# Reordered tail of the encoder block: the w_out, second-norm and final-norm schedule across PE, ACT and DVE, with a fused Newton step and an earlier weight split in the last head

A Trainium2 kernel in raw Bass, reviewed for correctness before it was run.

## The reference

~~~python
import math
import jax, jax.numpy as jnp
from jax import lax
import numpy as np
D_MODEL = 1024
BATCH = 1
SEQ = 512
DEPTH = 1
N_HEADS = 8
QK_NOPE_DIM = 64
QK_ROPE_DIM = 32
QK_DIM = QK_NOPE_DIM + QK_ROPE_DIM
V_HEAD_DIM = 64
Q_LORA_RANK = 256
KV_LORA_RANK = 128
ROPE_THETA = 10000.0
Q_BLOCK = 128
ATTN_WIDTH = N_HEADS * V_HEAD_DIM
LRU_WIDTH = 512
LRU_BLOCKS = 4
LRU_BLOCK_DIM = LRU_WIDTH // LRU_BLOCKS
CONV_WIDTH = 4
CONV_LEFT = 2
LRU_C = 8.0
N_DIRS = 2
N_BRANCHES = 2
D_FF = -(-8 * D_MODEL // (3 * 256)) * 256
NORM_EPS = 1e-6
C_QA = Q_LORA_RANK
C_KVA = C_QA + KV_LORA_RANK
C_KR = C_KVA + QK_ROPE_DIM
C_LX = C_KR + LRU_WIDTH
C_LY = C_LX + LRU_WIDTH
D_IN = C_LY + N_BRANCHES * D_MODEL
kernel_name = 'hybrid_mla_rglru_encoder'
def rmsnorm(x, g):
    xf = x.astype(jnp.float32)
    y = xf * lax.rsqrt(jnp.mean(xf * xf, axis=-1, keepdims=True) + NORM_EPS)
    return (y * g.astype(jnp.float32)).astype(x.dtype)
def rope_tables(seq):
    pos = jnp.arange(seq, dtype=jnp.float32)
    inv_freq = 1.0 / (ROPE_THETA ** (jnp.arange(0, QK_ROPE_DIM, 2, dtype=jnp.float32) / QK_ROPE_DIM))
    ang = pos[:, None] * inv_freq[None, :]
    return jnp.cos(ang), jnp.sin(ang)
def apply_rope(x, cos, sin):
    x1, x2 = jnp.split(x, 2, axis=-1)
    cos = cos.astype(x.dtype)
    sin = sin.astype(x.dtype)
    return jnp.concatenate([x1 * cos - x2 * sin, x2 * cos + x1 * sin], axis=-1)
def mla_mixer(q_a, kv_a, k_rope_raw, q_a_norm_g, w_q_b, kv_a_norm_g, w_kv_b):
    b, s, _ = q_a.shape
    cos, sin = rope_tables(s)
    q = (rmsnorm(q_a, q_a_norm_g) @ w_q_b).reshape(b, s, N_HEADS, QK_DIM)
    q_nope, q_rope = q[..., :QK_NOPE_DIM], q[..., QK_NOPE_DIM:]
    q_rope = apply_rope(q_rope, cos[:, None, :], sin[:, None, :])
    kv = (rmsnorm(kv_a, kv_a_norm_g) @ w_kv_b).reshape(b, s, N_HEADS, QK_NOPE_DIM + V_HEAD_DIM)
    k_nope, v = kv[..., :QK_NOPE_DIM], kv[..., QK_NOPE_DIM:]
    k_rope = apply_rope(k_rope_raw, cos, sin)
    q = jnp.concatenate([q_nope, q_rope], axis=-1)
    k = jnp.concatenate([k_nope, jnp.broadcast_to(k_rope[:, :, None, :], (b, s, N_HEADS, QK_ROPE_DIM))], axis=-1)
    scale = QK_DIM ** -0.5
    n_blk = s // Q_BLOCK
    q_blocks = q.reshape(b, n_blk, Q_BLOCK, N_HEADS, QK_DIM).transpose(1, 0, 2, 3, 4)
    def attend(qb):
        sc = jnp.einsum('bqhd,bkhd->bhqk', qb, k).astype(jnp.float32) * scale
        p = jax.nn.softmax(sc, axis=-1).astype(v.dtype)
        return jnp.einsum('bhqk,bkhd->bqhd', p, v)
    o = lax.map(attend, q_blocks)
    return o.transpose(1, 0, 2, 3, 4).reshape(b, s, ATTN_WIDTH)
def _lin_combine(left, right):
    a1, b1 = left
    a2, b2 = right
    return a1 * a2, a2 * b1 + b2
def rglru_bidir(xl, conv_w, conv_b, w_r, b_r, w_i, b_i, lam):
    b, s, w = xl.shape
    xp = jnp.pad(xl, ((0, 0), (CONV_LEFT, CONV_WIDTH - 1 - CONV_LEFT), (0, 0)))
    xc = sum(xp[:, j:j + s, :] * conv_w[j] for j in range(CONV_WIDTH)) + conv_b
    xb = xc.reshape(b, s, LRU_BLOCKS, LRU_BLOCK_DIM)
    r = jax.nn.sigmoid((jnp.einsum('bsnc,rncd->rbsnd', xb, w_r) + b_r[:, None, None]).astype(jnp.float32))
    i = jax.nn.sigmoid((jnp.einsum('bsnc,rncd->rbsnd', xb, w_i) + b_i[:, None, None]).astype(jnp.float32))
    r = r.reshape(N_DIRS, b, s, w)
    i = i.reshape(N_DIRS, b, s, w)
    log_a = -LRU_C * r * jax.nn.softplus(-lam.astype(jnp.float32))[:, None, None, :]
    a = jnp.exp(log_a)
    mult = jnp.sqrt(-jnp.expm1(2.0 * log_a))
    u = i * xc.astype(jnp.float32)[None] * mult
    _, h_fwd = lax.associative_scan(_lin_combine, (a[0], u[0]), axis=1)
    _, h_bwd = lax.associative_scan(_lin_combine, (a[1], u[1]), axis=1, reverse=True)
    return (h_fwd + h_bwd).astype(xl.dtype)
def setup_inputs(seed: int = 0) -> dict:
    key = jax.random.key(seed)
    ks = jax.random.split(key, 24)
    f32 = jnp.float32
    L = DEPTH
    def nrm(k, shape, fan_in):
        return jax.random.normal(k, shape, f32) * (fan_in ** -0.5)
    def gain(k, shape):
        return jnp.ones(shape, f32) + 0.01 * jax.random.normal(k, shape, f32)
    u = jax.random.uniform(ks[14], (L, N_DIRS, LRU_WIDTH), f32, 0.9, 0.999)
    a0 = u ** (1.0 / LRU_C)
    lru_lambda = jnp.log(a0) - jnp.log1p(-a0)
    return {
        'x': jax.random.normal(ks[0], (BATCH, SEQ, D_MODEL), f32),
        'norm1_g': gain(ks[1], (L, D_MODEL)),
        'w_in': nrm(ks[2], (L, D_MODEL, D_IN), D_MODEL),
        'q_a_norm_g': gain(ks[3], (L, Q_LORA_RANK)),
        'w_q_b': nrm(ks[4], (L, Q_LORA_RANK, N_HEADS * QK_DIM), Q_LORA_RANK),
        'kv_a_norm_g': gain(ks[5], (L, KV_LORA_RANK)),
        'w_kv_b': nrm(ks[6], (L, KV_LORA_RANK, N_HEADS * (QK_NOPE_DIM + V_HEAD_DIM)), KV_LORA_RANK),
        'w_o_attn': nrm(ks[7], (L, ATTN_WIDTH, D_MODEL), ATTN_WIDTH),
        'conv_w': nrm(ks[8], (L, CONV_WIDTH, LRU_WIDTH), CONV_WIDTH),
        'conv_b': 0.1 * jax.random.normal(ks[9], (L, LRU_WIDTH), f32),
        'w_rgate': nrm(ks[10], (L, N_DIRS, LRU_BLOCKS, LRU_BLOCK_DIM, LRU_BLOCK_DIM), LRU_BLOCK_DIM),
        'b_rgate': 0.1 * jax.random.normal(ks[11], (L, N_DIRS, LRU_BLOCKS, LRU_BLOCK_DIM), f32),
        'w_igate': nrm(ks[12], (L, N_DIRS, LRU_BLOCKS, LRU_BLOCK_DIM, LRU_BLOCK_DIM), LRU_BLOCK_DIM),
        'b_igate': 0.1 * jax.random.normal(ks[13], (L, N_DIRS, LRU_BLOCKS, LRU_BLOCK_DIM), f32),
        'lru_lambda': lru_lambda,
        'w_o_lru': nrm(ks[15], (L, LRU_WIDTH, D_MODEL), LRU_WIDTH),
        'w_out': nrm(ks[16], (L, D_MODEL, D_MODEL), D_MODEL),
        'norm2_g': gain(ks[17], (L, D_MODEL)),
        'w_ffn_gate': nrm(ks[18], (L, D_MODEL, D_FF), D_MODEL),
        'w_ffn_up': nrm(ks[19], (L, D_MODEL, D_FF), D_MODEL),
        'w_ffn_down': nrm(ks[20], (L, D_FF, D_MODEL), D_FF),
        'final_g': gain(ks[21], (D_MODEL,)),
    }
def reference(x, norm1_g, w_in, q_a_norm_g, w_q_b, kv_a_norm_g, w_kv_b, w_o_attn,
              conv_w, conv_b, w_rgate, b_rgate, w_igate, b_igate, lru_lambda, w_o_lru,
              w_out, norm2_g, w_ffn_gate, w_ffn_up, w_ffn_down, final_g):
    for l in range(DEPTH):
        h = rmsnorm(x, norm1_g[l])
        proj = h @ w_in[l]
        q_a = proj[..., :C_QA]
        kv_a = proj[..., C_QA:C_KVA]
        k_rope_raw = proj[..., C_KVA:C_KR]
        lru_x = proj[..., C_KR:C_LX]
        lru_y = proj[..., C_LX:C_LY]
        gate_logits = proj[..., C_LY:]
        attn = mla_mixer(q_a, kv_a, k_rope_raw, q_a_norm_g[l], w_q_b[l], kv_a_norm_g[l], w_kv_b[l]) @ w_o_attn[l]
        rec = rglru_bidir(lru_x, conv_w[l], conv_b[l], w_rgate[l], b_rgate[l], w_igate[l], b_igate[l], lru_lambda[l])
        rec = (jax.nn.gelu(lru_y) * rec) @ w_o_lru[l]
        gates = jax.nn.sigmoid(gate_logits.astype(jnp.float32)).astype(x.dtype)
        g_attn = gates[..., :D_MODEL]
        g_rec = gates[..., D_MODEL:]
        merged = g_attn * attn + g_rec * rec
        x = x + merged @ w_out[l]
        h2 = rmsnorm(x, norm2_g[l])
        x = x + (jax.nn.silu(h2 @ w_ffn_gate[l]) * (h2 @ w_ffn_up[l])) @ w_ffn_down[l]
    return rmsnorm(x, final_g)
_drawn_inputs = setup_inputs
def setup_inputs(seed=0):
    import zlib
    import numpy as np
    out = dict(_drawn_inputs(seed))
    spreads = {}
    factors = {'norm1_g': 8.0,
     'q_a_norm_g': 30.83,
     'kv_a_norm_g': 27.721,
     'b_rgate': 7.751,
     'b_igate': 3.865,
     'norm2_g': 39.557,
     'final_g': 30.215}
    for name, (base, spread) in spreads.items():
        noise = np.random.default_rng([zlib.crc32(name.encode()), seed]).standard_normal(out[name].shape)
        drawn = base * np.exp(spread * noise) if base else spread * noise
        out[name] = __import__('jax').numpy.asarray(drawn.astype(out[name].dtype))
    for name, factor in factors.items():
        out[name] = (out[name] * factor).astype(out[name].dtype)
    return out
~~~

## The kernel before

This version passed the check below.

Parts that the change does not touch are left out, as marked.

~~~python
from contextlib import ExitStack
import numpy as np
import concourse.bass as bass
from concourse import mybir
P = 128
ALU = mybir.AluOpType
ACT = mybir.ActivationFunctionType
AX_X = mybir.AxisListType.X
F32 = mybir.dt.float32
F32R = mybir.dt.float32r
D = 1024
SEQ = 512
KD = D // P
NT = SEQ // P
HEADS, NOPE, ROPE, VD = 8, 64, 32, 64
QK = NOPE + ROPE
HALF = ROPE // 2
QL, KVL = 256, 128
CA = QL + KVL + ROPE
W = 512
NB = W // P
TAPS, LEFT = 4, 2
LRU_C = 8.0
FF = 2816
FT = FF // P
EPS = 1e-6
SCALE = float(QK) ** -0.5
C_LX, C_LY, C_G = CA, CA + W, CA + 2 * W
T_X, T_A, T_G0, T_Y, T_V, T_G1 = 0, 4, 8, 10, 14, 15
T_HEAD = 16
T_R = T_HEAD + 4 * HEADS
T_OUT = T_R + 8
T_FFN = T_OUT + 8
T_DN = T_FFN + 2 * FT
PAIR_INC = 48
ROW_G1, ROW_G2, ROW_GQ, ROW_GKV, ROW_CW, ROW_CB, ROW_BR, ROW_BI, ROW_LAM = 0, 8, 16, 18, 19, 35, 39, 47, 55
N_ROWS = 63
# ... lines 38 to 44 left out
def build(nc, x, norm1_g, w_in, q_a_norm_g, w_q_b, kv_a_norm_g, w_kv_b, w_o_attn, conv_w, conv_b,
# ... lines 46 to 61 left out
    with ExitStack() as ctx:
        def sb(name, shape, dt=F32):
            return ctx.enter_context(nc.sbuf_tensor(name, shape, dt))
        def sem(name):
            return ctx.enter_context(nc.semaphore(name))
# ... lines 67 to 100 left out
        ps = ctx.enter_context(nc.psum_tensor("ps", [P, 8, SEQ], F32))
        FQA, FKVA, FK, FQ, FPT, FV = 0, 2, 3, 4, 5, 7
        FXC, FREC, FO, FACT = 4, 0, 4, 0
# ... lines 104 to 143 left out
        gl_ready = sem("gl_ready")
        t_done, pt_half, pt_ready, pv_done = sem("t_done"), sem("pt_half"), sem("pt_ready"), sem("pv_done")
        oc_ready, o_ready, ot_half, ot_ready = sem("oc_ready"), sem("o_ready"), sem("ot_half"), sem("ot_ready")
        rl_done, ra_done, rl_gated, ra_gated, mg_full, mg_half, mg_ready = (
            sem("rl_done"), sem("ra_done"), sem("rl_gated"), sem("ra_gated"), sem("mg_full"), sem("mg_half"),
            sem("mg_ready"))
        wo_done, x2_ready, h2_half, h2_ready = sem("wo_done"), sem("x2_ready"), sem("h2_half"), sem("h2_ready")
        silu_ready, act_ready = sem("silu_ready"), sem("act_ready")
        act_half, act_split = sem("act_half"), sem("act_split")
        dn_done, y2_ready, yg_ready, scale_ready, fin_ready, stored = (
            sem("dn_done"), sem("y2_ready"), sem("yg_ready"), sem("scale_ready"), sem("fin_ready"), sem("stored"))
        dve_step = sem("dve_step")
        block = ctx.enter_context(nc.Block())
        def raw_view(kind, slot, j):
            r = raw[:, slot, :]
            if kind == "cols":
                return r.rearrange("p (k n) -> p k n", k=KD)[:, :, P * j:P * j + P]
            if kind == "a":
                return r[:, 0:4 * CA].rearrange("p (k n) -> p k n", k=4)[:, 2 * j:2 * j + 2, :]
            if kind == "wo":
# ... lines 164 to 205 left out
        def tiles_in(t):
            return 2 if t == T_G0 else 1
        def split_hi(act, t0, dt=0):
            kind = kind_of(t0)
            if t0 % 2 == 0:
# ... lines 211 to 263 left out
        def _(sync):
# ... lines 265 to 281 left out
            load_lru_x(1)
            def row_load(r, src):
                sync.dma_start(rows[r:r + src.shape[0], :], src).then_inc(prm_in, 16)
            row_load(ROW_CW, conv_w[0].rearrange("j (n p) -> (j n) p", p=P))
            row_load(ROW_CB, conv_b[0].rearrange("(n p) -> n p", p=P))
# ... lines 287 to 292 left out
            for p in (2, 3):
                load(p, 0, slot(p)[:, 0:4 * CA].rearrange("p (k n) -> p k n", k=4),
                     w_in_v[:, 4 * (p - 2):4 * (p - 2) + 4, 0:CA])
            sync.dma_start(tab_k[:, :, :, :], rope_k).then_inc(tab_in, 16)
            sync.dma_start(tab_q[:, :], rope_q).then_inc(tab_in, 16)
            def load_lru_gates(p, d, col, inc):
                for part, src in ((0, w_r_v), (1, w_i_v)):
# ... lines 300 to 307 left out
            with sync.Fori(0, HEADS) as h:
                load(p_head, h * 2, slot(p_head)[:, 0:2 * QK].rearrange("p (k n) -> p k n", k=2),
                     w_qb_v[:, :, bass.ds(h * QK, QK)], inc=32)
                sync.dma_start(slot(p_head)[:, 1024:1024 + P], w_kvb_v[:, bass.ds(h * (NOPE + VD), NOPE + VD)]).then_inc(
                    raw_in[p_head % 2], 16)
                load(p_head + 1, h * 2, k_major(p_head + 1, KD), w_in_v[:, :, bass.ds(h * 256 + C_G, 256)])
            for n, src in enumerate((w_ol_v, w_oa_v, w_ol_v, w_oa_v)):
                load(T_R // 2 + n, 0, k_major(T_R // 2 + n, 4), src[:, :, 512 * (n // 2):512 * (n // 2) + 512])
            sync.wait_ge(rec_full, NB)
            sync.dma_start(xt[:, :, :], x_v).then_inc(x_back, 16)
            sync.dma_start(fin_g[:, :], final_g.rearrange("(a n) -> a n", a=1).to_broadcast([P, D])).then_inc(fin_in, 16)
            for n in range(4):
                load(T_OUT // 2 + n, 0, k_major(T_OUT // 2 + n, 4),
# ... lines 321 to 324 left out
                load(p_ffn + 1, i * 2, k_major(p_ffn + 1, KD), w_fu_v[:, :, bass.ds(i * 256, 256)])
            p_dn = T_DN // 2
            with sync.Fori(0, FT // 4) as i:
                for j in range(2):
                    load(p_dn + j, i * 2, k_major(p_dn + j, 2), w_fd_v[:, bass.ds(i * 4 + 2 * j, 2), :])
            load(p_dn + FT // 2 - 1, 0, k_major(p_dn + FT // 2 - 1, 2), w_fd_v[:, FT - 2:FT, :])
            for t in range(NT):
                for c in range(2):
                    col = slice(512 * c, 512 * c + 512)
                    sync.wait_ge(fin_ready, 2 * t + c + 1)
                    sync.dma_start(out_v[:, t, col], xt[:, t, col]).then_inc(stored, 16)
            sync.wait_ge(stored, 16 * 2 * NT)
        @block.gpsimd
        def _(pool):
            nc.gpsimd.memset(ident[:, :], 0.0).then_inc(s_ident, 1)
            pool.wait_ge(s_ident, 1)
            nc.gpsimd.affine_select(out=ident[:, :], in_=ident[:, :], compare_op=ALU.not_equal, fill=1.0,
                                    base=0, pattern=[[-1, P]], channel_multiplier=1).then_inc(s_ident, 1)
            nc.gpsimd.memset(xp[:, :, 0:LEFT], 0.0)
            nc.gpsimd.memset(xp[:, :, LEFT + SEQ:], 0.0).then_inc(s_pad, 1)
# ... lines 345 to 366 left out
            with pool.Fori(0, NB - 1) as n:
# ... lines 368 to 370 left out
                pool.wait_ge(scan_done, n + NB + 2)
                nc.gpsimd.tensor_tensor(lru_r[0][:, n, :], lru_r[0][:, n, :], lru_h[:, n, :], ALU.add).then_inc(hsum_ready, 1)
                pool.wait_ge(hsum_ready, n + 1)
                nc.gpsimd.tensor_tensor(lru_h[:, n, :], lru_r[0][:, n, :], lru_y[:, n, :], ALU.mult).then_inc(rec_full, 1)
# ... lines 375 to 378 left out
            for t in range(NT):
                for c in range(2):
                    col = slice(512 * c, 512 * c + 512)
                    pool.wait_ge(y2_ready, 2 * t + c + 1)
                    nc.gpsimd.tensor_tensor(yg[:, 2 * t + c, :], xt[:, t, col], fin_g[:, col], ALU.mult).then_inc(yg_ready, 1)
        @block.scalar
        def _(act):
            act.dma_start(rows[ROW_G1:ROW_G1 + KD, :], norm1_g[0].rearrange("(n p) -> n p", p=P)).then_inc(g1_in, 16)
            act.wait_ge(s_ident, 2)
            nc.scalar.activation(nwt[:, 7:8], ident[:, 0:1], ACT.Sqrt)
            sums = [0]
            def square_sum(src, r, t, junk, back=1):
                if sums[0] > back:
                    act.wait_ge(ssq_ready, sums[0] - back)
                sums[0] += 1
                nc.scalar.activation(junk, src, ACT.Square, accum_out=ssq[:, r, t:t + 1]).then_inc(ssq_ready, 1)
            def root(r, t, n, count):
                act.wait_ge(rms_ready, count)
                nc.scalar.activation(rstd[:, r, t:t + n], rms[:, r, t:t + n], ACT.Sqrt).then_inc(rstd_ready, 1)
            def norm_hi(row, base, half, n0, count):
                tok = slice(256 * half, 256 * half + 256)
                for b in range(KD // 2):
                    act.wait_ge(xT_done, n0 + 4 * half + b + 1)
                    for j in range(2):
                        d = 2 * b + j
                        nc.scalar.activation(hT_hi[:, d, tok], ps[:, base + b, 256 * j:256 * j + 256], ACT.Copy,
                                             scale=prm[:, row + d:row + d + 1]).then_inc(count, 1)
            for half in range(2):
                for t in (2 * half, 2 * half + 1):
# ... lines 408 to 421 left out
            for n in range(NB):
                tile_used(act, T_X + n)
                nc.scalar.activation(xp[:, n, LEFT:LEFT + SEQ], ps[:, n, :], ACT.Copy).then_inc(xp_ready, 1)
                split_hi(act, T_A + n)
            for n in range(NB):
                act.wait_ge(xc_full, n + 1)
                nc.scalar.activation(f_hi[:, FXC + n, :], xc[:, n, :], ACT.Copy).then_inc(xc_half, 1)
                if n == 0:
                    split_hi(act, T_G0)
                if n in (2, 3):
                    split_hi(act, T_Y + n - 2)
            def gate_sigmoids(d, part):
                for n in range(NB):
                    gates_done(act, d, part, n)
# ... lines 436 to 454 left out
            act.wait_ge(aT_done, 4)
            nc.scalar.activation(f_hi[NOPE:QK, FK, :], ps[NOPE:QK, 7, :], ACT.Copy).then_inc(aT_half, 1)
            split_hi(act, T_G1)
            for m in range(NB):
# ... lines 459 to 466 left out
            def decay_block(d, n):
                col, r = n + NB * d, lru_r[d][:, n, :]
                nc.scalar.activation(lru_a, r, ACT.Exp, scale=decay[:, 1, bass.ds(col, 1)])
                nc.scalar.activation(lru_t, r, ACT.Tanh, scale=decay[:, 0, bass.ds(col, 1)])
                nc.scalar.activation(r, r, ACT.Exp, scale=decay[:, 2, bass.ds(col, 1)]).then_inc(exp3_ready, 1)
            def k_hi(h):
                tile_used(act, h * 4 + T_HEAD + 1)
                nc.scalar.activation(f_hi[0:NOPE, FK, :], ps[0:NOPE, 1, :], ACT.Copy).then_inc(k_half, 1)
            def q_hi(h):
                act.wait_ge(q_full, h + 1)
                nc.scalar.activation(f_hi[0:QK, FQ, :], q_f[0:QK, :], ACT.Copy).then_inc(q_half, 1)
            def rec_hi(n):
                act.wait_ge(rec_full, n + 1)
                nc.scalar.activation(f_hi[:, FREC + n, :], lru_h[:, n, :], ACT.Copy).then_inc(rec_half, 1)
            def o_hi(n):
                nc.scalar.activation(f_hi[:, FO + n, :], o_t[:, n, :], ACT.Copy).then_inc(ot_half, 1)
            def head(h, h0, d, last=False):
                t0, dt = T_HEAD + 4 * h0 + 4, (h - h0) * 4
                for t in range(NT):
                    act.wait_ge(nb_ready, h * 2 + t // 2 + 1)
                    nc.scalar.activation(prob[:, t, :], ps[:, 4 + t, :], ACT.Exp, bias=nbias[:, t:t + 1], scale=SCALE,
                                         accum_out=psum_p[:, t:t + 1]).then_inc(e_ready, 1)
                act.wait_ge(scan_done, h + 1)
                decay_block(d, h - NB * (1 - d))
                tile_used(act, h * 4 + T_HEAD + 2)
                if not d:
                    act.wait_ge(turned, NB)
                nc.scalar.activation(store[:, h * 2, :], ps[:, 2, :], ACT.Tanh, scale=0.5).then_inc(gl_ready, 1)
                split_hi(act, t0, dt)
                if not last:
                    split_hi(act, t0 + 1, dt)
                for kt in range(NT):
                    act.wait_ge(t_done, h * 4 + kt + 1)
                    if kt >= 2:
                        act.wait_ge(pv_done, h * 4 + kt - 1)
                    nc.scalar.activation(f_hi[:, FPT + kt % 2, :], ps[:, 4 + kt, :], ACT.Copy).then_inc(pt_half, 1)
                    if kt == 1:
                        if not last:
                            split_hi(act, t0 + 2, dt)
                        act.wait_ge(m2_ready, h + 1)
                        nc.scalar.activation(lru_m[:, :], lru_m[:, :], ACT.Sqrt).then_inc(mult_ready, 1)
                    if last and kt == 1:
                        rec_hi(0)
                        rec_hi(1)
                    if last and kt == 2:
                        rec_hi(2)
                if not last:
                    k_hi(h + 1)
                act.wait_ge(pv_done, h * 4 + 4)
                nc.scalar.activation(o_half[0:VD, :], ps[VD:P, 4, :], ACT.Copy).then_inc(oc_ready, 1)
                if not last:
                    q_hi(h + 1)
                    split_hi(act, t0 + 3, dt)
                tile_used(act, h * 4 + T_HEAD + 3)
                nc.scalar.activation(store[:, h * 2 + 1, :], ps[:, 3, :], ACT.Tanh, scale=0.5).then_inc(gl_ready, 1)
            act.wait_ge(decay_ready, 3)
            act.wait_ge(sig_ready, 16)
            k_hi(0)
            q_hi(0)
            with act.Fori(0, NB) as h:
                head(h, 0, 1)
            with act.Fori(NB, HEADS - 1) as h:
                head(h, 0, 0)
            head(HEADS - 1, HEADS - 1, 0, last=True)
            split_hi(act, T_R + 1)
            rec_hi(NB - 1)
            split_hi(act, T_R + 2)
            for n in range(NB - 1):
                o_hi(n)
            split_hi(act, T_R + 3)
            act.wait_ge(o_ready, HEADS + 1)
            o_hi(NB - 1)
            for n in range(4):
                split_hi(act, T_R + 4 + n)
            for m in range(KD):
                act.wait_ge(mg_full, m + 1)
                nc.scalar.activation(hT_hi[:, m, :], store[:, m, :], ACT.Copy, scale=0.5).then_inc(mg_half, 1)
                for t in {3: (0, 1), 4: (2,), 6: (3,)}.get(m, ()):
                    split_hi(act, T_OUT + t)
            for t in range(4):
                split_hi(act, T_OUT + 4 + t)
            for t in range(2):
                split_hi(act, T_FFN + t)
            for t in range(NT):
                act.wait_ge(x2_ready, NT + t + 1)
                square_sum(xt[:, t, :], 2, t, sq_junk[:, t % 2, :])
                if t < NT - 1:
                    root(2, t, 1, 4 + t)
            norm_hi(ROW_G2, 0, 0, KD, h2_half)
            root(2, NT - 1, 1, NT + 3)
            for t in (2, 3):
                split_hi(act, T_FFN + t)
            norm_hi(ROW_G2, 0, 1, KD, h2_half)
            act.sem_inc(silu_ready, 2)
            def act_hi(n0, dn=0):
                act.wait_ge(act_ready, dn + n0 + 3)
                nc.scalar.activation(f_hi[:, FACT + n0 % 4, :], store[:, dn + n0, :], ACT.Copy).then_inc(act_half, 1)
            def ffn(i, i0):
                for j in range(2):
# ... lines 566 to 576 left out
                ffn(i, 0)
            ffn(FT // 2 - 1, FT // 2 - 1)
            with act.Fori(0, 4) as i:
                for j in range(4):
                    split_hi(act, T_DN + 4 + j, i * 4)
                    act_hi(4 + j, i * 4)
            for n in (FT - 2, FT - 1):
                split_hi(act, T_DN + n)
                act_hi(n)
            for t in range(NT):
                for c in range(2):
                    act.wait_ge(y2_ready, 2 * t + c + 1)
                    square_sum(xt[:, t, 512 * c:512 * c + 512], 3, 2 * t + c, sq_junk[:, c, 0:512])
                root(3, t, 1, NT + 4 + t)
                act.wait_ge(scale_ready, t + 1)
                for c in range(2):
                    act.wait_ge(yg_ready, 2 * t + c + 1)
                    nc.scalar.activation(xt[:, t, 512 * c:512 * c + 512], yg[:, 2 * t + c, :], ACT.Copy,
                                         scale=rstd[:, 3, t:t + 1]).then_inc(fin_ready, 1)
        @block.vector
        def _(dve):
            steps = [0]
            def link(ins):
                steps[0] += 1
                ins.then_inc(dve_step, 1)
                dve.wait_ge(dve_step, steps[0])
            def mean(r, t, n, width, ssq_count):
                dve.wait_ge(ssq_ready, ssq_count)
                link(nc.vector.tensor_scalar(mse[:, r, t:t + n], ssq[:, r, t:t + n], 1.0 / width, EPS, ALU.mult, ALU.add))
            def inverse(r, t, n):
                nc.vector.reciprocal(rms[:, r, t:t + n], mse[:, r, t:t + n]).then_inc(rms_ready, 1)
            def refine(r, t, n, rstd_count, done=None):
                y, m, z = rstd[:, r, t:t + n], mse[:, r, t:t + n], nwt[:, 0:n]
                dve.wait_ge(rstd_ready, rstd_count)
                link(nc.vector.tensor_tensor(z, y, y, ALU.mult))
                link(nc.vector.tensor_tensor(z, z, m, ALU.mult))
                link(nc.vector.tensor_scalar(z, z, -0.5, 1.5, ALU.mult, ALU.add))
                ins = nc.vector.tensor_tensor(y, y, z, ALU.mult)
                if done is None:
                    link(ins)
                else:
                    ins.then_inc(done, 1)
            def norm_begin(r, t, ssq_count):
                mean(r, t, 1, D, ssq_count)
                inverse(r, t, 1)
            def norm_end(r, t, dst, rstd_count):
                refine(r, t, 1, rstd_count)
                nc.vector.tensor_scalar(dst, xt[:, t, :], rstd[:, r, t:t + 1], None, ALU.mult).then_inc(xn_ready, 1)
            def norm_lo(row, base, half, count, done):
                tok = slice(256 * half, 256 * half + 256)
                for b in range(KD // 2):
                    dve.wait_ge(count, KD * half + 2 * b + 2)
                    for j in range(2):
                        d = 2 * b + j
                        nc.vector.scalar_tensor_tensor(
                            hT_lo[:, d, tok], ps[:, base + b, 256 * j:256 * j + 256], prm[:, row + d:row + d + 1],
                            hT_hi[:, d, tok].bitcast(F32), ALU.mult, ALU.subtract).then_inc(done, 1)
            dve.wait_ge(prm_t, 1)
            nc.vector.tensor_copy(prm[:, ROW_G1:ROW_G1 + KD], ps[:, 7, 0:KD]).then_inc(prm_ready, 1)
            for half in range(2):
# ... lines 637 to 639 left out
                for t in (2 * half, 2 * half + 1):
                    nc.vector.tensor_scalar(xt[:, t, :], xt[:, t, :], rstd[:, 0, t:t + 1], None, ALU.mult).then_inc(xn_ready, 1)
                split_lo(dve, 2 * half)
                if half:
# ... lines 644 to 729 left out
            def qk_lo(h):
# ... lines 731 to 733 left out
                dve.wait_ge(q_prod, h + 1)
                nc.vector.tensor_tensor(q_f[NOPE:QK, :], q_f[NOPE:QK, :], q_s[NOPE:QK, :], ALU.add).then_inc(q_full, 1)
                dve.wait_ge(k_half, h + 1)
                nc.vector.tensor_tensor(f_lo[0:NOPE, FK, :], ps[0:NOPE, 1, :], f_hi[0:NOPE, FK, :].bitcast(F32),
# ... lines 738 to 749 left out
            def head(h, h0, d, out_slice, last=False):
# ... lines 751 to 762 left out
                for t in range(NT):
                    dve.wait_ge(e_ready, h * 4 + t + 1)
                    nc.vector.reciprocal(rsum[:, t:t + 1], psum_p[:, t:t + 1]).then_inc(rs_ready, 1)
                    dve.wait_ge(rs_ready, h * 4 + t + 1)
                    nc.vector.tensor_scalar(prob[:, t, :], prob[:, t, :], rsum[:, t:t + 1], None, ALU.mult).then_inc(p_ready, 1)
                dve.wait_ge(exp3_ready, h + 1)
                nc.vector.scalar_tensor_tensor(lru_m[:, :], r, 1.0, lru_t, ALU.add, ALU.mult).then_inc(m2_ready, 1)
                split_lo(dve, t0, dt)
                if not last:
# ... lines 772 to 776 left out
                    if kt == 1 and not last:
                        split_lo(dve, t0 + 2, dt)
                    if last and kt == 1:
                        rec_lo(0)
                        rec_lo(1)
                    if last and kt == 2:
                        rec_lo(2)
                if not last:
                    qk_lo(h + 1)
                if d:
                    dve.wait_ge(ixc_ready, 2 * NB)
                dve.wait_ge(oc_ready, h + 1)
                nc.vector.tensor_tensor(out_slice, ps[0:VD, 4, :], o_half[0:VD, :], ALU.add).then_inc(o_ready, 1)
                if not last:
                    split_lo(dve, t0 + 3, dt)
                dve.wait_ge(u_ready, h + 1)
                nc.vector.tensor_tensor_scan(r, lru_a, lru_i[d][:, n, :], 0.0, ALU.mult, ALU.add).then_inc(scan_done, 1)
            qk_lo(0)
            with dve.Fori(0, NB // 2) as i:
                for j in range(2):
                    head(i * 2 + j, 0, 1, o_t[VD * j:VD * j + VD, i, :])
            with dve.Fori(NB // 2, HEADS // 2 - 1) as i:
                for j in range(2):
                    head(i * 2 + j, 0, 0, o_t[VD * j:VD * j + VD, i, :])
            for h in (HEADS - 2, HEADS - 1):
                head(h, h, 0, o_t[VD * (h % 2):VD * (h % 2) + VD, h // 2, :], last=h == HEADS - 1)
            dve.wait_ge(scan_done, 2 * NB + 1)
            dve.wait_ge(turned, NB)
            link(nc.vector.tensor_tensor(lru_h[:, NB - 1, :], lru_h[:, NB - 1, :], lru_r[0][:, NB - 1, :], ALU.add))
            nc.vector.tensor_tensor(lru_h[:, NB - 1, :], lru_h[:, NB - 1, :], lru_y[:, NB - 1, :], ALU.mult).then_inc(rec_full, 1)
            split_lo(dve, T_R + 1)
            rec_lo(NB - 1)
            split_lo(dve, T_R + 2)
            for n in range(NB - 1):
                o_lo(n)
            split_lo(dve, T_R + 3)
            o_lo(NB - 1)
            dve.wait_ge(gl_ready, 2 * HEADS + 2)
            for half in range(2):
                for m in range(4 * half, 4 * half + 4):
                    branch_done(dve, rl_done, 0, m)
                    nc.vector.scalar_tensor_tensor(store[:, KD + m, :], store[:, KD + m, :], 1.0, ps[:, m % 4, :],
                                                   ALU.add, ALU.mult).then_inc(rl_gated, 1)
                    if m % 2 == 0:
                        split_lo(dve, T_R + 4 * half + 4 + m % 4 // 2) if not half else split_lo(dve, T_OUT + m % 4 // 2)
                for m in range(4 * half, 4 * half + 4):
                    branch_done(dve, ra_done, 1, m)
                    nc.vector.scalar_tensor_tensor(store[:, m, :], store[:, m, :], 1.0, ps[:, 4 + m % 4, :],
                                                   ALU.add, ALU.mult).then_inc(ra_gated, 1)
                    dve.wait_ge(ra_gated, m + 1)
                    dve.wait_ge(rl_gated, m + 1)
                    nc.vector.tensor_tensor(store[:, m, :], store[:, m, :], store[:, KD + m, :], ALU.add).then_inc(mg_full, 1)
                    dve.wait_ge(mg_half, m + 1)
                    nc.vector.scalar_tensor_tensor(hT_lo[:, m, :], store[:, m, :], 0.5, hT_hi[:, m, :].bitcast(F32),
                                                   ALU.mult, ALU.subtract).then_inc(mg_ready, 1)
                    if m % 2 == 0:
                        split_lo(dve, T_R + 4 * half + 6 + m % 4 // 2) if not half else split_lo(dve, T_OUT + 2 + m % 4 // 2)
            for t in range(4):
                split_lo(dve, T_OUT + 4 + t)
            dve.wait_ge(x_back, 16)
            for c in range(2):
                if c == 1:
                    split_lo(dve, T_FFN)
                for t in range(NT):
                    w_out_done(dve, c, t)
                    part = xt[:, t, 512 * c:512 * c + 512]
                    nc.vector.tensor_tensor(part, part, ps[:, 4 * c + t, :], ALU.add).then_inc(x2_ready, 1)
                    if c == 1:
                        if t == 0:
                            split_lo(dve, T_FFN + 1)
                        if t >= 1:
                            norm_end(2, t - 1, xn[:, t - 1, :], 3 + t)
                        norm_begin(2, t, 3 * NT + t + 1)
            norm_lo(ROW_G2, 0, 0, h2_half, h2_ready)
            norm_end(2, NT - 1, xn[:, NT - 1, :], NT + 3)
            for t in (2, 3):
                split_lo(dve, T_FFN + t)
            norm_lo(ROW_G2, 0, 1, h2_half, h2_ready)
            nc.vector.sem_inc(act_ready, 2)
            def act_lo(n0, dn=0):
                dve.wait_ge(act_half, dn + n0 + 1)
                nc.vector.tensor_tensor(f_lo[:, FACT + n0 % 4, :], store[:, dn + n0, :],
                                        f_hi[:, FACT + n0 % 4, :].bitcast(F32), ALU.subtract).then_inc(act_split, 1)
            def ffn(i, i0):
# ... lines 861 to 873 left out
                ffn(i, 0)
            ffn(FT // 2 - 1, FT // 2 - 1)
            with dve.Fori(0, 4) as i:
                for j in range(4):
                    split_lo(dve, T_DN + 4 + j, i * 4)
                    act_lo(4 + j, i * 4)
            for n in (FT - 2, FT - 1):
                split_lo(dve, T_DN + n)
                act_lo(n)
            for t in range(NT):
                for c in range(2):
                    dve.wait_ge(dn_done, 2 * t + c + 1)
                    part = xt[:, t, 512 * c:512 * c + 512]
                    nc.vector.tensor_tensor(part, part, ps[:, 2 * t + c, :], ALU.add).then_inc(y2_ready, 1)
                dve.wait_ge(ssq_ready, 4 * NT + 2 * t + 2)
                two = slice(2 * t, 2 * t + 2)
                link(nc.vector.tensor_scalar(mse[:, 3, two], ssq[:, 3, two], 1.0 / D, 0.5 * EPS, ALU.mult, ALU.add))
                link(nc.vector.tensor_tensor(mse[:, 3, t:t + 1], mse[:, 3, 2 * t:2 * t + 1], mse[:, 3, 2 * t + 1:2 * t + 2], ALU.add))
                inverse(3, t, 1)
                refine(3, t, 1, NT + 4 + t, done=scale_ready)
        @block.tensor
        def _(pe):
            def cols_tile(t0, dt, bank, ks=range(KD)):
                wh = split_view(w_hi, "cols", t0 % 4)
                wl = split_view(w_lo, "cols", t0 % 4)
                if 0 in ks:
                    pe.wait_ge(w_ready, dt + t0 + 1)
                for k in ks:
                    last = product(ps[:, bank, :], wh[:, k, :], wl[:, k, :], hT_hi[:, k, :], hT_lo[:, k, :],
# ... lines 903 to 908 left out
            nc.tensor.transpose(ps[:, 7, 0:KD], rows[0:KD, :], ident[0:KD, 0:KD]).then_inc(prm_t, 1)
            def transpose_half(src, count, half, base):
                for j in range(2):
                    t = 2 * half + j
                    pe.wait_ge(xn_ready, count + t + 1)
                    for d in range(KD):
                        col = 256 * (d % 2) + P * j
                        ins = nc.tensor.transpose(ps[:, base + d // 2, col:col + P], src[:, t, P * d:P * d + P], ident[:, :])
                        if j and d % 2:
                            ins.then_inc(xT_done, 1)
            def half_tile(t0, bank, half, h_sem=None):
                tok = slice(256 * half, 256 * half + 256)
                wh, wl = split_view(w_hi, "cols", t0 % 4), split_view(w_lo, "cols", t0 % 4)
                pe.wait_ge(w_ready, t0 + 1)
                for k in range(KD):
                    if h_sem is not None:
                        pe.wait_ge(h_sem, KD * half + k + 1)
                    last = product(ps[:, bank, tok], wh[:, k, :], wl[:, k, :], hT_hi[:, k, tok], hT_lo[:, k, tok],
                                   k == 0, k == KD - 1)
                return last
            def norm_and_tiles(src, count, base, t0, bank, h_sem, bank_free=None):
                transpose_half(src, count, 0, base)
                for j in range(4):
                    if bank_free is not None:
                        bank_free(j)
                    half_tile(t0 + j, bank + j, 0, h_sem if not j else None)
                    if j == 1:
                        transpose_half(src, count, 1, base)
                for j in range(4):
                    used(half_tile(t0 + j, bank + j, 1, h_sem if not j else None))
                    if j == 0 and bank_free is None:
                        pe.wait_ge(prm_in, 16 * 8)
                        nc.tensor.transpose(ps[:, 7, 0:N_ROWS], rows[0:N_ROWS, :],
                                            ident[0:N_ROWS, 0:N_ROWS]).then_inc(prm_t, 1)
            pe.wait_ge(prm_ready, 1)
            norm_and_tiles(xt, 0, 4, T_X, 0, h_ready)
            pe.wait_ge(prm_ready, 2)
            for n in range(4):
                t0 = T_A + n
                pe.wait_ge(w_ready, t0 + 1)
                wh, wl = split_view(w_hi, "a", t0 % 4), split_view(w_lo, "a", t0 % 4)
                for kk in range(2):
                    k = 2 * n + kk
                    for t in range(NT):
                        tok = slice(P * t, P * t + P)
# ... lines 954 to 958 left out
            def lru_gates(d, t0):
                pe.wait_ge(w_ready, t0 + tiles_in(t0))
                for part in range(2):
                    for n in range(NB):
# ... lines 963 to 990 left out
            pe.wait_ge(aT_ready, 4)
            pe.wait_ge(w_ready, T_V + 1)
            for t in range(NT):
                tok = slice(P * t, P * t + P)
# ... lines 995 to 1089 left out
            for branch in range(2):
                for j in range(2):
                    for c in range(2):
                        wo_product(1, branch, j, c, range(0, 4))
            def w_out_product(n, kk, t):
                k, c, slot, wcol = 2 * (n % 4) + kk, n // 4, (T_OUT + n) % 4, slice(512 * kk, 512 * kk + 512)
                tok = slice(P * t, P * t + P)
                return product(ps[:, 4 * c + t, :], hT_hi[:, k, tok], hT_lo[:, k, tok],
                               w_hi[:, slot, wcol], w_lo[:, slot, wcol], k == 0, k == KD - 1)
            for n in range(6):
                c = n // 4
                pe.wait_ge(w_ready, T_OUT + n + 1)
                for kk in range(2):
                    k = 2 * (n % 4) + kk
                    if c == 0:
                        pe.wait_ge(mg_ready, k + 1)
                    if k == 0:
                        pe.wait_ge(ra_gated if c else rl_gated, KD)
                    for t in range(NT):
                        last = w_out_product(n, kk, t)
                        if k == KD - 1 and t < NT - 1:
                            last.then_inc(wo_done, 1)
                used(last)
            pe.wait_ge(w_ready, T_OUT + 8)
            for t in range(NT):
                for n in (6, 7):
                    for kk in range(2):
                        last = w_out_product(n, kk, t)
                    if t == NT - 1:
                        used(last)
                    elif n == 7:
                        last.then_inc(wo_done, 1)
            pe.wait_ge(x2_ready, NT)
            norm_and_tiles(xn, NT, 0, T_FFN, 4, h2_ready, bank_free=lambda j: pe.wait_ge(x2_ready, NT + j + 1))
            with pe.Fori(1, FT // 2) as i:
                for part in range(2):
                    for j in range(2):
                        pe.wait_ge(act_ready if part else silu_ready, i * 2 + j + 1)
                        used(cols_tile(T_FFN + 2 * part + j, i * 4, 4 + 2 * part + j))
            def down(n0, dn, toks):
                pe.wait_ge(w_ready, dn + T_DN + n0 + 1)
                pe.wait_ge(act_split, dn + n0 + 1)
                for t in toks:
# ... lines 1133 to 1145 left out
            with pe.Fori(0, 4) as i:
                for j in range(4):
                    used(down(4 + j, i * 4, range(NT)))
            pe.wait_ge(w_ready, T_DN + FT)
            pe.wait_ge(act_split, FT)
            for t in range(NT):
                for c in range(2):
                    down_part(FT - 2, t, c, False)
                    down_part(FT - 1, t, c, True).then_inc(dn_done, 1)
_INS = ["x", "norm1_g", "w_in", "q_a_norm_g", "w_q_b", "kv_a_norm_g", "w_kv_b", "w_o_attn", "conv_w", "conv_b",
        "w_rgate", "b_rgate", "w_igate", "b_igate", "lru_lambda", "w_o_lru", "w_out", "norm2_g", "w_ffn_gate",
        "w_ffn_up", "w_ffn_down", "final_g"]
def kernel(**inputs):
# ... lines 1159 to 1163 left out
    for name, a in [(n, inputs[n]) for n in _INS] + [("rope_q", tab_q), ("rope_k", tab_k)]:
        a = np.ascontiguousarray(a)
        arrays[f"in_{name}_dram"] = a
        args.append(nc.dram_tensor(f"in_{name}_dram", a.shape, mybir.dt.from_np(a.dtype), kind="ExternalInput").ap())
    args.append(nc.dram_tensor("out_dram", (1, SEQ, D), F32, kind="ExternalOutput").ap())
# ... lines 1169 to 1172 left out
~~~

## The change

The change shortens serial stretches late in the kernel. The second column half of w_out is computed token tile by token tile, and the transposes of the first half of the normalised tokens are placed ahead of the last token tile's products, so the norm overlaps matmuls. The final norm is pipelined by one token tile, with ACT scaling the left half of each row and DVE the right half, each signalled on its own semaphore. The 1/D factor moves into the Square activation, one Newton multiply pair becomes a single instruction, and the split of tile T_R + 1 moves into the last head.

~~~diff
--- before.py
+++ after.py
@@ -149,10 +149,11 @@
             sem("mg_ready"))
         wo_done, x2_ready, h2_half, h2_ready = sem("wo_done"), sem("x2_ready"), sem("h2_half"), sem("h2_ready")
         silu_ready, act_ready = sem("silu_ready"), sem("act_ready")
         act_half, act_split = sem("act_half"), sem("act_split")
-        dn_done, y2_ready, yg_ready, scale_ready, fin_ready, stored = (
-            sem("dn_done"), sem("y2_ready"), sem("yg_ready"), sem("scale_ready"), sem("fin_ready"), sem("stored"))
+        dn_done, y2_ready, yg_ready, scale_ready, fin_left, fin_right, stored = (
+            sem("dn_done"), sem("y2_ready"), sem("yg_ready"), sem("scale_ready"), sem("fin_left"), sem("fin_right"),
+            sem("stored"))
         dve_step = sem("dve_step")
         block = ctx.enter_context(nc.Block())
         def raw_view(kind, slot, j):
             r = raw[:, slot, :]
@@ -330,9 +331,9 @@
             load(p_dn + FT // 2 - 1, 0, k_major(p_dn + FT // 2 - 1, 2), w_fd_v[:, FT - 2:FT, :])
             for t in range(NT):
                 for c in range(2):
                     col = slice(512 * c, 512 * c + 512)
-                    sync.wait_ge(fin_ready, 2 * t + c + 1)
+                    sync.wait_ge(fin_right if c else fin_left, t + 1)
                     sync.dma_start(out_v[:, t, col], xt[:, t, col]).then_inc(stored, 16)
             sync.wait_ge(stored, 16 * 2 * NT)
         @block.gpsimd
         def _(pool):
@@ -386,13 +387,13 @@
             act.dma_start(rows[ROW_G1:ROW_G1 + KD, :], norm1_g[0].rearrange("(n p) -> n p", p=P)).then_inc(g1_in, 16)
             act.wait_ge(s_ident, 2)
             nc.scalar.activation(nwt[:, 7:8], ident[:, 0:1], ACT.Sqrt)
             sums = [0]
-            def square_sum(src, r, t, junk, back=1):
+            def square_sum(src, r, t, junk, back=1, scale=1.0):
                 if sums[0] > back:
                     act.wait_ge(ssq_ready, sums[0] - back)
                 sums[0] += 1
-                nc.scalar.activation(junk, src, ACT.Square, accum_out=ssq[:, r, t:t + 1]).then_inc(ssq_ready, 1)
+                nc.scalar.activation(junk, src, ACT.Square, scale=scale, accum_out=ssq[:, r, t:t + 1]).then_inc(ssq_ready, 1)
             def root(r, t, n, count):
                 act.wait_ge(rms_ready, count)
                 nc.scalar.activation(rstd[:, r, t:t + n], rms[:, r, t:t + n], ACT.Sqrt).then_inc(rstd_ready, 1)
             def norm_hi(row, base, half, n0, count):
@@ -511,8 +512,10 @@
                     if last and kt == 2:
                         rec_hi(2)
                 if not last:
                     k_hi(h + 1)
+                else:
+                    split_hi(act, t0 + 1)
                 act.wait_ge(pv_done, h * 4 + 4)
                 nc.scalar.activation(o_half[0:VD, :], ps[VD:P, 4, :], ACT.Copy).then_inc(oc_ready, 1)
                 if not last:
                     q_hi(h + 1)
@@ -527,9 +530,8 @@
                 head(h, 0, 1)
             with act.Fori(NB, HEADS - 1) as h:
                 head(h, 0, 0)
             head(HEADS - 1, HEADS - 1, 0, last=True)
-            split_hi(act, T_R + 1)
             rec_hi(NB - 1)
             split_hi(act, T_R + 2)
             for n in range(NB - 1):
                 o_hi(n)
@@ -544,17 +546,21 @@
                 for t in {3: (0, 1), 4: (2,), 6: (3,)}.get(m, ()):
                     split_hi(act, T_OUT + t)
             for t in range(4):
                 split_hi(act, T_OUT + 4 + t)
-            for t in range(2):
-                split_hi(act, T_FFN + t)
-            for t in range(NT):
+            def norm_square(t):
                 act.wait_ge(x2_ready, NT + t + 1)
                 square_sum(xt[:, t, :], 2, t, sq_junk[:, t % 2, :])
-                if t < NT - 1:
-                    root(2, t, 1, 4 + t)
+            for t in range(2):
+                norm_square(t)
+                root(2, t, 1, 4 + t)
+            norm_square(2)
+            split_hi(act, T_FFN)
             norm_hi(ROW_G2, 0, 0, KD, h2_half)
-            root(2, NT - 1, 1, NT + 3)
+            root(2, 2, 1, 6)
+            split_hi(act, T_FFN + 1)
+            norm_square(3)
+            root(2, 3, 1, 7)
             for t in (2, 3):
                 split_hi(act, T_FFN + t)
             norm_hi(ROW_G2, 0, 1, KD, h2_half)
             act.sem_inc(silu_ready, 2)
@@ -582,18 +588,22 @@
                     act_hi(4 + j, i * 4)
             for n in (FT - 2, FT - 1):
                 split_hi(act, T_DN + n)
                 act_hi(n)
+            def last_square(t, c):
+                act.wait_ge(y2_ready, 2 * t + c + 1)
+                square_sum(xt[:, t, 512 * c:512 * c + 512], 3, 2 * t + c, sq_junk[:, c, 0:512], scale=float(D) ** -0.5)
+            def last_scale(t):
+                act.wait_ge(scale_ready, t + 1)
+                act.wait_ge(yg_ready, 2 * t + 1)
+                nc.scalar.activation(xt[:, t, 0:512], yg[:, 2 * t, :], ACT.Copy, scale=rstd[:, 3, t:t + 1]).then_inc(fin_left, 1)
             for t in range(NT):
-                for c in range(2):
-                    act.wait_ge(y2_ready, 2 * t + c + 1)
-                    square_sum(xt[:, t, 512 * c:512 * c + 512], 3, 2 * t + c, sq_junk[:, c, 0:512])
+                last_square(t, 0)
+                if t:
+                    last_scale(t - 1)
+                last_square(t, 1)
                 root(3, t, 1, NT + 4 + t)
-                act.wait_ge(scale_ready, t + 1)
-                for c in range(2):
-                    act.wait_ge(yg_ready, 2 * t + c + 1)
-                    nc.scalar.activation(xt[:, t, 512 * c:512 * c + 512], yg[:, 2 * t + c, :], ACT.Copy,
-                                         scale=rstd[:, 3, t:t + 1]).then_inc(fin_ready, 1)
+            last_scale(NT - 1)
         @block.vector
         def _(dve):
             steps = [0]
             def link(ins):
@@ -607,10 +617,13 @@
                 nc.vector.reciprocal(rms[:, r, t:t + n], mse[:, r, t:t + n]).then_inc(rms_ready, 1)
             def refine(r, t, n, rstd_count, done=None):
                 y, m, z = rstd[:, r, t:t + n], mse[:, r, t:t + n], nwt[:, 0:n]
                 dve.wait_ge(rstd_ready, rstd_count)
-                link(nc.vector.tensor_tensor(z, y, y, ALU.mult))
-                link(nc.vector.tensor_tensor(z, z, m, ALU.mult))
+                if n == 1:
+                    link(nc.vector.scalar_tensor_tensor(z, y, m, y, ALU.mult, ALU.mult))
+                else:
+                    link(nc.vector.tensor_tensor(z, y, y, ALU.mult))
+                    link(nc.vector.tensor_tensor(z, z, m, ALU.mult))
                 link(nc.vector.tensor_scalar(z, z, -0.5, 1.5, ALU.mult, ALU.add))
                 ins = nc.vector.tensor_tensor(y, y, z, ALU.mult)
                 if done is None:
                     link(ins)
@@ -782,8 +795,10 @@
                     if last and kt == 2:
                         rec_lo(2)
                 if not last:
                     qk_lo(h + 1)
+                else:
+                    split_lo(dve, t0 + 1)
                 if d:
                     dve.wait_ge(ixc_ready, 2 * NB)
                 dve.wait_ge(oc_ready, h + 1)
                 nc.vector.tensor_tensor(out_slice, ps[0:VD, 4, :], o_half[0:VD, :], ALU.add).then_inc(o_ready, 1)
@@ -803,9 +818,8 @@
             dve.wait_ge(scan_done, 2 * NB + 1)
             dve.wait_ge(turned, NB)
             link(nc.vector.tensor_tensor(lru_h[:, NB - 1, :], lru_h[:, NB - 1, :], lru_r[0][:, NB - 1, :], ALU.add))
             nc.vector.tensor_tensor(lru_h[:, NB - 1, :], lru_h[:, NB - 1, :], lru_y[:, NB - 1, :], ALU.mult).then_inc(rec_full, 1)
-            split_lo(dve, T_R + 1)
             rec_lo(NB - 1)
             split_lo(dve, T_R + 2)
             for n in range(NB - 1):
                 o_lo(n)
@@ -833,23 +847,27 @@
                         split_lo(dve, T_R + 4 * half + 6 + m % 4 // 2) if not half else split_lo(dve, T_OUT + 2 + m % 4 // 2)
             for t in range(4):
                 split_lo(dve, T_OUT + 4 + t)
             dve.wait_ge(x_back, 16)
-            for c in range(2):
-                if c == 1:
-                    split_lo(dve, T_FFN)
-                for t in range(NT):
-                    w_out_done(dve, c, t)
-                    part = xt[:, t, 512 * c:512 * c + 512]
-                    nc.vector.tensor_tensor(part, part, ps[:, 4 * c + t, :], ALU.add).then_inc(x2_ready, 1)
-                    if c == 1:
-                        if t == 0:
-                            split_lo(dve, T_FFN + 1)
-                        if t >= 1:
-                            norm_end(2, t - 1, xn[:, t - 1, :], 3 + t)
-                        norm_begin(2, t, 3 * NT + t + 1)
+            def residual_1(t, c):
+                w_out_done(dve, c, t)
+                part = xt[:, t, 512 * c:512 * c + 512]
+                nc.vector.tensor_tensor(part, part, ps[:, 4 * c + t, :], ALU.add).then_inc(x2_ready, 1)
+            for t in range(NT):
+                residual_1(t, 0)
+            for t in range(2):
+                residual_1(t, 1)
+                norm_begin(2, t, 3 * NT + t + 1)
+                norm_end(2, t, xn[:, t, :], 4 + t)
+            residual_1(2, 1)
+            norm_begin(2, 2, 4 * NT - 1)
+            split_lo(dve, T_FFN)
             norm_lo(ROW_G2, 0, 0, h2_half, h2_ready)
-            norm_end(2, NT - 1, xn[:, NT - 1, :], NT + 3)
+            residual_1(3, 1)
+            split_lo(dve, T_FFN + 1)
+            norm_begin(2, 3, 4 * NT)
+            for t in (2, 3):
+                norm_end(2, t, xn[:, t, :], 4 + t)
             for t in (2, 3):
                 split_lo(dve, T_FFN + t)
             norm_lo(ROW_G2, 0, 1, h2_half, h2_ready)
             nc.vector.sem_inc(act_ready, 2)
@@ -879,19 +897,30 @@
                     act_lo(4 + j, i * 4)
             for n in (FT - 2, FT - 1):
                 split_lo(dve, T_DN + n)
                 act_lo(n)
+            def residual(t, c):
+                dve.wait_ge(dn_done, 2 * t + c + 1)
+                part = xt[:, t, 512 * c:512 * c + 512]
+                nc.vector.tensor_tensor(part, part, ps[:, 2 * t + c, :], ALU.add).then_inc(y2_ready, 1)
+            def last_root(t):
+                dve.wait_ge(ssq_ready, 4 * NT + 2 * t + 2)
+                link(nc.vector.scalar_tensor_tensor(mse[:, 3, t:t + 1], ssq[:, 3, 2 * t:2 * t + 1], EPS,
+                                                    ssq[:, 3, 2 * t + 1:2 * t + 2], ALU.add, ALU.add))
+                inverse(3, t, 1)
+            def last_scale(t):
+                refine(3, t, 1, NT + 4 + t, done=scale_ready)
+                dve.wait_ge(scale_ready, t + 1)
+                dve.wait_ge(yg_ready, 2 * t + 2)
+                nc.vector.tensor_scalar(xt[:, t, 512:D], yg[:, 2 * t + 1, :], rstd[:, 3, t:t + 1], None,
+                                        ALU.mult).then_inc(fin_right, 1)
             for t in range(NT):
-                for c in range(2):
-                    dve.wait_ge(dn_done, 2 * t + c + 1)
-                    part = xt[:, t, 512 * c:512 * c + 512]
-                    nc.vector.tensor_tensor(part, part, ps[:, 2 * t + c, :], ALU.add).then_inc(y2_ready, 1)
-                dve.wait_ge(ssq_ready, 4 * NT + 2 * t + 2)
-                two = slice(2 * t, 2 * t + 2)
-                link(nc.vector.tensor_scalar(mse[:, 3, two], ssq[:, 3, two], 1.0 / D, 0.5 * EPS, ALU.mult, ALU.add))
-                link(nc.vector.tensor_tensor(mse[:, 3, t:t + 1], mse[:, 3, 2 * t:2 * t + 1], mse[:, 3, 2 * t + 1:2 * t + 2], ALU.add))
-                inverse(3, t, 1)
-                refine(3, t, 1, NT + 4 + t, done=scale_ready)
+                residual(t, 0)
+                if t:
+                    last_scale(t - 1)
+                residual(t, 1)
+                last_root(t)
+            last_scale(NT - 1)
         @block.tensor
         def _(pe):
             def cols_tile(t0, dt, bank, ks=range(KD)):
                 wh = split_view(w_hi, "cols", t0 % 4)
@@ -926,9 +955,8 @@
                     last = product(ps[:, bank, tok], wh[:, k, :], wl[:, k, :], hT_hi[:, k, tok], hT_lo[:, k, tok],
                                    k == 0, k == KD - 1)
                 return last
             def norm_and_tiles(src, count, base, t0, bank, h_sem, bank_free=None):
-                transpose_half(src, count, 0, base)
                 for j in range(4):
                     if bank_free is not None:
                         bank_free(j)
                     half_tile(t0 + j, bank + j, 0, h_sem if not j else None)
@@ -940,8 +968,9 @@
                         pe.wait_ge(prm_in, 16 * 8)
                         nc.tensor.transpose(ps[:, 7, 0:N_ROWS], rows[0:N_ROWS, :],
                                             ident[0:N_ROWS, 0:N_ROWS]).then_inc(prm_t, 1)
             pe.wait_ge(prm_ready, 1)
+            transpose_half(xt, 0, 0, 4)
             norm_and_tiles(xt, 0, 4, T_X, 0, h_ready)
             pe.wait_ge(prm_ready, 2)
             for n in range(4):
                 t0 = T_A + n
@@ -1095,32 +1124,34 @@
                 k, c, slot, wcol = 2 * (n % 4) + kk, n // 4, (T_OUT + n) % 4, slice(512 * kk, 512 * kk + 512)
                 tok = slice(P * t, P * t + P)
                 return product(ps[:, 4 * c + t, :], hT_hi[:, k, tok], hT_lo[:, k, tok],
                                w_hi[:, slot, wcol], w_lo[:, slot, wcol], k == 0, k == KD - 1)
-            for n in range(6):
-                c = n // 4
+            for n in range(4):
                 pe.wait_ge(w_ready, T_OUT + n + 1)
                 for kk in range(2):
-                    k = 2 * (n % 4) + kk
-                    if c == 0:
-                        pe.wait_ge(mg_ready, k + 1)
+                    k = 2 * n + kk
+                    pe.wait_ge(mg_ready, k + 1)
                     if k == 0:
-                        pe.wait_ge(ra_gated if c else rl_gated, KD)
+                        pe.wait_ge(rl_gated, KD)
                     for t in range(NT):
                         last = w_out_product(n, kk, t)
                         if k == KD - 1 and t < NT - 1:
                             last.then_inc(wo_done, 1)
                 used(last)
-            pe.wait_ge(w_ready, T_OUT + 8)
+            pe.wait_ge(ra_gated, KD)
             for t in range(NT):
-                for n in (6, 7):
+                if t == NT - 1:
+                    pe.wait_ge(x2_ready, NT)
+                    transpose_half(xn, NT, 0, 0)
+                for n in range(4, 8):
+                    if t == 0:
+                        pe.wait_ge(w_ready, T_OUT + n + 1)
                     for kk in range(2):
                         last = w_out_product(n, kk, t)
                     if t == NT - 1:
                         used(last)
                     elif n == 7:
                         last.then_inc(wo_done, 1)
-            pe.wait_ge(x2_ready, NT)
             norm_and_tiles(xn, NT, 0, T_FFN, 4, h2_ready, bank_free=lambda j: pe.wait_ge(x2_ready, NT + j + 1))
             with pe.Fori(1, FT // 2) as i:
                 for part in range(2):
                     for j in range(2):
~~~

## The check

The check is the build for the chip, then a run in the instruction-level simulator with its race detector on. The run must end, and the outputs must be finite and agree with the reference within bounds. The ways it can end:

A. it passes
B. a data race: two accesses to the same memory (SBUF, PSUM or DRAM) that nothing orders, a PSUM bank conflict among them
C. a semaphore race: a wait that different increments can meet, or an increment or clear that is not ordered with a wait and can change what the wait sees
D. deadlock or hang: instructions wait on each other for ever, whether the build finds the cycle, the simulator stops, or the run times out
E. NaN or inf turns up in an output or on the way
F. wrong values: finite, but they differ from the reference by more than the check allows
G. a read of memory that was never written or still holds another tile's data, or an access out of bounds
H. the build refuses the kernel: no space, an operand or instruction that the hardware rules do not allow, or a check of the builder such as low-precision accumulation
I. the chip stops the program with an error

## The review, before the run

Least trusted place: the second norm, where transposes, `hT` rewrites and w_out products now overlap.

**PSUM there.**
- The c=0 products sit in banks 0–3 and the c=1 products in banks 4–7.
- `transpose_half(xn, NT, 0, 0)` overwrites banks 0–3 behind `pe.wait_ge(x2_ready, NT)`. DVE issues all four `residual_1(t, 0)` first, so count 4 means exactly those reads.
- The t=3 products go to bank 7 while ACT and DVE read banks 0–3.
- `norm_lo` reads bank b only after `h2_half` shows ACT has finished both slices of it.
- Half-1 transposes rewrite banks 0–3 after `half_tile(T_FFN)`, which waits for `h2_ready` up to 8, so `norm_lo` half 0 is done.
- FFN banks 4+j wait for `x2_ready` ≥ 5..8, which is `residual_1(j, 1)`.

**hT rewritten while w_out runs.** `norm_hi` half 0 writes tokens 0–255. The t=0,1 products precede the transposes in PE order, and those transposes raise `xT_done` to 9..12. The t=3 products read tokens 384–511, so no bytes are shared. Half 1 waits for 13..16, after every w_out product.

**Weight slots.** Tiles T_OUT+4..7 fill all four slots and are marked `used` only at t=3, after the earlier token tiles have read them. `split_hi(T_FFN + j)` therefore cannot overwrite a live slot. `used` still counts tiles in order. `wo_done` still gets three increments per c.

**Cycle search.**
- PE at t=3 needs `xn_ready` 5 and 6. DVE produces them from `wo_done` 4 and 5 plus ACT roots 4 and 5. ACT issues those before `split_hi(act, T_FFN)`, the first step that needs PE's t=3 work.
- `residual_1(2, 1)` needs t=2, which is already issued.
- `residual_1(3, 1)` needs tile T_OUT+7, which PE finishes before its first FFN tile.
- PE's j=1 tile needs `split_lo(T_FFN + 1)`. Half-1 transposes need `norm_end` 2 and 3, then j=2 and j=3 need splits 2 and 3. DVE issues them in that order, and ACT matches it.

**Counts.** Twelve squares come before this norm. The waits 13, 14, 15 (`4 * NT - 1`) and 16 match the order of issue. `rms_ready` and `rstd_ready` run 4..7 here, then 8..11 in the final norm.

**Final norm.**
- DVE's write to `xt[:, t, 512:D]` follows `yg_ready` ≥ 2t+2, covering the pool read. It also follows `ssq_ready` ≥ 18+2t in `last_root(t)`, covering ACT's square read.
- ACT's left write waits for `yg_ready` ≥ 2t+1 and `scale_ready`.
- `fin_left` and `fin_right` each have one producer, and sync waits for t+1 on the matching one.
- DVE `last_scale(t-1)` needs ACT's root t-1, issued before ACT's `last_scale(t-1)`. ACT needs `y2_ready` 2t+1 next, which DVE issued just before. There is no cycle.
- `sq_junk` alternates, and `square_sum` still waits for the second-last square.

**DVE same-engine hazards.** The fused `scalar_tensor_tensor(z, y, m, y, ...)` is linked. `m` was linked when written. The in-place `y` write is followed by `dve.wait_ge(scale_ready, t + 1)` before `rstd` is read and before `nwt` is reused. `norm_end` reads `xt` after the `ssq_ready` wait, which orders it after the residual write through ACT.

**Last head.** `t0` is 48, equal to T_R, and dt is 0, so `t0 + 1` is T_R+1. Its slot belonged to tile 45, which `k_hi(7)` already saw used. Both engines keep the split order. Sync's reload of `xt` still comes after the T_R+3 split.

**Build and numerics.** The operand order of `scalar_tensor_tensor` matches existing calls, with [P,1] operands starting at partition 0. The Trainium skill's ScalarE activation page gives func(scale·in + bias), so scale 1/32 inside Square yields x²/1024 exactly scaled. The sum `(ssq0 + EPS) + ssq1` is the mean plus epsilon. y·m·y is the same Newton term.

**Residual doubt.** `sq_junk`, `xn` and `yg` may alias other buffers in declarations not shown. ACT squares and `xn` writes now start while PE still reads `hT` and the weight slots, but the old order also overlapped them with such reads.

Chances: A 90%, B 4%, C 1%, D 2%, E 0.5%, F 1.5%, G 0.5%, H 0.5%, I 0%.

Forecast: A

## The result

The version passed the check.

## Which parts matter

Each of these was run through the same check:

- the change without its part at lines 883 to 944 (from `for t in range(NT):`) of the kernel before: failed with a data race ("PsumBankConflict: PSUM bank conflict (core 0): Activation READ(ps) and the earlier PE WRITE(ps) both use PSUM bank 0, partitions 0-31, and nothing orders them: the earlier instruction is PE instruction #1639 and engine Activation is only synchronized with PE instructions through #1620. Two engines may not access one 2048-byte PSUM bank within the same 32-partition quadrant at the same time, reads included and whether or not their bytes overlap (here partitions 0-127 on PE and 0-127 on Activation): the bank is one single-ported RAM per partition and the h")
- the change without its part at lines 1099 to 1122 (from `for n in range(6):`) of the kernel before: deadlocked ("DeadlockException: Deadlock detected! / simulate(): machine quiescent with 70 timeline(s) still parked — deadlock: /   core 0 I-2021: parked on SemWait { wait: SyncWait { sync_type: semaphore, id: 186, ant_name: Some("h2_half"), wait_mode: sem_ge_imm, wait_value: Some(2), wait_reg: None }, receive_overhead_ns: 7 }")

## Why

Two runs with a part left out bear on the riskiest place: the first-half transposes of the second norm.

**One set of first-half transposes per norm.** The change deletes `transpose_half(src, count, 0, base)` from `norm_and_tiles`. It adds `transpose_half(xt, 0, 0, 4)` before the first call, and `transpose_half(xn, NT, 0, 0)` inside the w_out loop at `if t == NT - 1:`. Each norm therefore still raises `xT_done` by four per half, the count that `norm_hi` expects.

**Doubled.** The part at lines 883 to 944 contains both the deletion and the first re-added call. With it left out, `norm_and_tiles` transposes `xn` a second time. Nothing on PE waits for ACT's reads before that. The run ended in a bank 0 conflict between an Activation read and an earlier PE write.

The printed numbers fit. ACT issues `split_hi(act, T_FFN)` just before `norm_hi`, and T_FFN takes the slot of T_OUT+4. Suppose ACT's last known PE instruction is the `used` matmul for n=4 at the last token tile. If `product` issues three matmuls, n = 5, 6, 7 with two `kk` each give 18 more, and the next PE instruction is the repeated set's first transpose. That is 19 later, and 1639 − 1620 = 19. The body of `product` and the waits in `split_hi` are left out, so this is a fit and not a proof. The part also spans DVE's last loop, but the conflict reported is the PSUM one.

**Missing.** With the part at lines 1099 to 1122 left out, the old w_out loop returns, and nothing transposes `xn`'s first half.
- On ACT, `split_hi(act, T_FFN)` is followed by `norm_hi(ROW_G2, 0, 0, KD, h2_half)`, whose first wait is `xT_done` ≥ 9. The first norm supplied only 8.
- On DVE, `split_lo(dve, T_FFN)` is followed by `norm_lo`, whose first wait is `h2_half` ≥ 2. This is the parked wait printed.
- On PE, `half_tile` j=0 waits for `h2_ready` ≥ 1. The half-1 transposes, which could raise `xT_done`, come later, after j=1.

So ACT waits for PE, PE for DVE and DVE for ACT. The message shows one of 70 parked timelines. The other two links are read from the code.

**Places that rest on the code alone (not run).**
- Transposes over banks 0–3 are held by `pe.wait_ge(x2_ready, NT)`. DVE issues all four `residual_1(t, 0)` first, so 4 cannot be reached by a second-half add. Interleaving the two halves would break that.
- `norm_hi` half 0 rewrites tokens 0–255 of `hT_hi` while PE multiplies the last token tile, which reads 384–511. Placing the transposes one token tile earlier would still be disjoint, since t=2 reads 256–383. Two earlier would not be.
- Slots of T_OUT+4..7 are released by `used(last)` only at `t == NT - 1`. Releasing on an earlier trip would let a split overwrite live weights.
- `fin_left` and `fin_right` each have one producer, so sync's `t + 1` is exact. One shared counter fed by two engines could be met by the wrong half.
- DVE's right-half write follows `ssq_ready` ≥ 4·NT + 2t + 2 and `yg_ready` ≥ 2t + 2, which cover ACT's square and the pool's read.
- Scale 1/32 inside Square replaces `1.0 / D`, and EPS enters once instead of half in each of two terms. The pass shows the values stay within bounds.

The printed code does not show whether `sq_junk`, `xn` and `yg` alias other buffers; the pass, with the race detector on, shows that no conflict through them was found in the simulator. The bodies of the omitted helpers and whether the schedule is faster stay open.

## On a chip

No chip run or timing is shown, so the gain in time is open. The Trainium skill's VectorE perf-modes page reports that a dependent DVE instruction can read stale data on trn2 without a semaphore; the code covers the new chains with `link` and `dve.wait_ge(scale_ready, t + 1)`, but a chip run of them is not shown.

## The review in hindsight

The forecast was right. The deciding steps were the PSUM paragraph, the paragraph on `hT` and the cycle search. The first tied the overwrite of banks 0–3 to `x2_ready` ≥ 4, and the second counted the moved transposes as "`xT_done` to 9..12" with half 1 at 13..16. The two part-left-out runs disturb that arrangement: a second set rewrites bank 0 with no wait for ACT's reads, and a missing set leaves `xT_done` at 8.

There is one real gap. The review never states that the call was deleted from the shared helper and must be put back at both call sites. It covers the second norm's copy but not `transpose_half(xt, 0, 0, 4)` at the first. That pairing was visible in the diff and took two lines to close. The aliasing doubt was left open fairly, because the declarations are not shown.

## What to carry to other kernels

When a step moves out of a helper that is called from several places, check that every call site performs it exactly once: here a doubled set gave a PSUM bank conflict, and a missing one gave a deadlock on a semaphore two engines away. Count the semaphore it raises over the whole kernel and compare with every wait on it. For work moved ahead over a reused PSUM bank, find the wait that proves earlier readers are done and the one that holds off later writers; the Trainium skill's PSUM page says the hardware does not arbitrate such an overlap.
